# A change to a kernel

A Trainium2 kernel in raw Bass. Each change is traced through the code before it is run; then its result is given, and at the end why.

## The inputs

From the reference program:

~~~python
D_MODEL = 1024
BATCH = 1
SEQ = 512
DEPTH = 1
CHUNK = 64
Q_BLOCK = 128
GLA_HEADS = 4
GLA_DK = 128
GLA_DV = 256
GLA_RANK = 16
GLA_TAU = 16.0
GLA_QK = GLA_HEADS * GLA_DK
GLA_V = GLA_HEADS * GLA_DV
FOX_HEADS = 8
FOX_HD = 128
FOX_W = FOX_HEADS * FOX_HD
N_EXPERTS = 32
TOP_K = 4
D_FF = 1024
SWIGLU_LIMIT = 7.0
SWIGLU_ALPHA = 1.702
MOE_BLOCK = 128
LN_EPS = 1e-5
DEEPNORM_ALPHA = (2 * DEPTH) ** 0.25
DEEPNORM_BETA = (8 * DEPTH) ** -0.25
IN_SPLITS = (GLA_QK, GLA_QK, GLA_V, GLA_RANK, GLA_V, FOX_W, FOX_W, FOX_W, FOX_HEADS, D_MODEL, D_MODEL)
IN_COLS = sum(IN_SPLITS)
kernel_name = "gla_fox_gated_hybrid_moe_deepnorm"
_drawn_inputs = setup_inputs
def setup_inputs(seed: int = 0) -> dict:
    key = jax.random.key(seed)
    ks = jax.random.split(key, 24)
    L, D, E = DEPTH, D_MODEL, N_EXPERTS
    nrm = lambda k, shape: jax.random.normal(k, shape, jnp.float32)
    col_scale = np.ones((IN_COLS,), np.float32)
    off = 2 * GLA_QK
    col_scale[off:off + GLA_V] = DEEPNORM_BETA
    off = 2 * GLA_QK + GLA_V + GLA_RANK + GLA_V + 2 * FOX_W
    col_scale[off:off + FOX_W] = DEEPNORM_BETA
    w_in = nrm(ks[1], (L, D, IN_COLS)) * (D ** -0.5) * jnp.asarray(col_scale)
    return {
        "x": nrm(ks[0], (BATCH, SEQ, D)),
        "ln_in_g": 1.0 + 0.02 * nrm(ks[2], (D,)),
        "ln_in_b": 0.02 * nrm(ks[3], (D,)),
        "w_in": w_in,
        "w_gla_gate_up": nrm(ks[4], (L, GLA_RANK, GLA_QK)) * (GLA_RANK ** -0.5),
        "b_gla_gate": 1.0 + 0.5 * nrm(ks[5], (L, GLA_QK)),
        "g_gla_norm": 1.0 + 0.02 * nrm(ks[6], (L, GLA_DV)),
        "b_forget": 4.0 + 0.5 * nrm(ks[7], (L, FOX_HEADS)),
        "w_gla_proj": nrm(ks[8], (L, GLA_V, D)) * (GLA_V ** -0.5) * DEEPNORM_BETA,
        "w_fox_proj": nrm(ks[9], (L, FOX_W, D)) * (FOX_W ** -0.5) * DEEPNORM_BETA,
        "w_out": nrm(ks[10], (L, D, D)) * (D ** -0.5) * DEEPNORM_BETA,
        "ln_mix_g": 1.0 + 0.02 * nrm(ks[11], (L, D)),
        "ln_mix_b": 0.02 * nrm(ks[12], (L, D)),
        "w_router": nrm(ks[13], (L, D, E)) * (D ** -0.5),
        "b_router": 0.01 * nrm(ks[14], (L, E)),
        "w_gate_up": nrm(ks[15], (L, E, D, 2 * D_FF)) * (D ** -0.5) * DEEPNORM_BETA,
        "b_gate_up": 0.02 * nrm(ks[16], (L, E, 2 * D_FF)),
        "w_down": nrm(ks[17], (L, E, D_FF, D)) * (D_FF ** -0.5) * DEEPNORM_BETA,
        "b_down": 0.02 * nrm(ks[18], (L, E, D)),
        "ln_ffn_g": 1.0 + 0.02 * nrm(ks[19], (L, D)),
        "ln_ffn_b": 0.02 * nrm(ks[20], (L, D)),
    }
def setup_inputs(seed=0):
    import zlib
    import numpy as np
    out = dict(_drawn_inputs(seed))
    spreads = {}
    factors = {'w_gla_gate_up': 4.491,
     'g_gla_norm': 29.232,
     'b_forget': 57.112,
     'b_router': 6.92,
     'b_gate_up': 8.0,
     'b_down': 6.319,
     'ln_ffn_g': 8.042,
     'ln_ffn_b': 8.362,
     'w_fox_proj': 3.687}
    for name, (base, spread) in spreads.items():
        noise = np.random.default_rng([zlib.crc32(name.encode()), seed]).standard_normal(out[name].shape)
        drawn = base * np.exp(spread * noise) if base else spread * noise
        out[name] = __import__('jax').numpy.asarray(drawn.astype(out[name].dtype))
    for name, factor in factors.items():
        out[name] = (out[name] * factor).astype(out[name].dtype)
    return out
~~~

## The kernel

This version passes the check below. Parts that the changes do not touch are left out, as marked.

~~~python
import numpy as np
import concourse.bass as bass
from concourse import mybir
ALU = mybir.AluOpType
ACT = mybir.ActivationFunctionType
F32 = mybir.dt.float32
F32R = mybir.dt.float32r
BF16 = mybir.dt.bfloat16
I32 = mybir.dt.int32
U32 = mybir.dt.uint32
AX_X = mybir.AxisListType.X
P = 128
D = 1024
T = 512
TT = T // P
KT = D // P
# ... lines 17 to 22 left out
E = 32
TOPK = 4
FF = 1024
LIMIT, SLOPE = 7.0, 1.702
EPS = 1e-5
ALPHA = 2.0 ** 0.25
BIG = 4096.0
OVMAX = 16
# ... lines 31 to 42 left out
XRAW, XSPL = 6, 4
# ... lines 44 to 64 left out
GUC, DNC = KT, 4
# ... lines 66 to 71 left out
class Steps:
    def __init__(self, engine, sem, start):
        self.engine, self.sem, self.start, self.used = engine, sem, start, 0
    def link(self, instruction):
        self.used += 1
        instruction.then_inc(self.sem, 1)
        self.engine.wait_ge(self.sem, self.start + self.used)
    def mark(self, instruction):
        self.used += 1
        instruction.then_inc(self.sem, 1)
    def join(self):
        self.engine.wait_ge(self.sem, self.start + self.used)
def build(nc, a, out):
    base = -(-nc.sbuf_base // 128) * 128
    def at(name, kb, shape, dtype=F32):
        return nc.alloc_sbuf_tensor_at(name, shape, dtype, offset=base + int(kb * 1024))
# ... lines 88 to 122 left out
    bias_raw = at("bias_raw", 176, [P, 768])
    bias_hi = at("bias_hi", 179, [P, 768], F32R)
    bias_lo = at("bias_lo", 182, [P, 768], F32R)
    h2 = at("h2", 80, [P, TT, D])
# ... lines 127 to 150 stand in the diff
    raw2 = at("raw2", 128, [P, XRAW - RAW, CE])
    whi2 = at("whi2", 96, [P, CE], F32R)
    wlo2 = at("wlo2", 112, [P, CE], F32R)
    slots = at("slots", 124, [P, TT, P], F32R)
    xg = at("xg", 144, [P, D])
    xT_hi = at("xT_hi", 148, [P, KT, P], F32R)
    xT_lo = at("xT_lo", 152, [P, KT, P], F32R)
# ... lines 158 to 166 left out
    ident = at("ident", 192, [P, P])
    suffix = at("suffix", 192.5, [P, P])
    incl = at("incl", 193, [P, P])
    strict = at("strict", 193.5, [P, P])
    ones = at("ones", 194, [P, P])
# ... lines 172 to 174 left out
    iota = at("iota", 195.5, [P, T])
    w_rt = at("w_rt", 197.5, [P, KT, E])
# ... lines 177 to 180 left out
    b_rt = at("b_rt", 201.25, [P, E])
# ... lines 182 to 193 left out
    stats = vec(TT, 12)
    mv = vec(TT, 2)
    rstd = vec(TT)
# ... lines 197 to 204 left out
    tokcode = vec(TT)
    destcode = vec(TT, TOPK)
    queue = vec(4, 2)
    ovexp = vec(1)
    eps_c = vec(1)
    ovbase = vec(1)
    gidx = at("gidx", 202.75, [P, 1], U32)
    didx = at("didx", 202.875, [P, 1], U32)
    psA = nc.alloc_psum_tensor("psA", [P, 4, 512], F32)
    psX = nc.alloc_psum_tensor("psX", [P, 4, 512], F32)
    psD, psT = psX[:, 0:2, :], psX[:, 2:4, :]
# ... lines 216 to 222 left out
    S = nc.alloc_semaphore
    const_ready = S("const_ready")
# ... lines 225 to 243 left out
        S("ds_done"), S("st_ready"), S("go_done"), S("gsq_done"), S("gms_done"), S("gla_out"))
    f_done, f_evac, fneg_zero, fneg_hi, fneg_lo = (
        S("f_done"), S("f_evac"), S("fneg_zero"), S("fneg_hi"), S("fneg_lo"))
    at_score, at_max, at_exp, at_prob, at_turn, at_probT, at_out, at_evac = (
# ... lines 248 to 254 stand in the diff
    slot_ready, tab_done, tab_ready = S("slot_ready"), S("tab_done"), S("tab_ready")
    xg_in, xt_done, xT_hi_s, xT_lo_s = S("xg_in"), S("xt_done"), S("xT_hi_s"), S("xT_lo_s")
    tile_used = S("tile_used")
    bdn_scaled = S("bdn_scaled")
# ... lines 259 to 261 left out
    wo_done, wo_evac = S("wo_done"), S("wo_evac")
# ... lines 263 to 270 left out
    dve_seq, act_seq, fin_seq = S("dve_seq"), S("act_seq"), S("fin_seq")
    var_ready, std_ready, gsqrt_done = S("var_ready"), S("std_ready"), S("gsqrt_done")
# ... lines 273 to 310 left out
    def _(sp):
        for t in range(TT):
            sp.dma_start(xt[:, t, :], x_tiles[t]).then_inc(x_in[t], 16)
        sources = {n: a[n][0] for n in ("w_in", "w_gla_proj", "w_fox_proj", "w_out")}
        for c, (kind, j, source, col) in enumerate(DENSE):
            if c >= RAW:
                o = c - RAW
                sp.wait_ge(hi_ready, o + 1)
                sp.wait_ge(lo_ready, o + 1)
            src = sources[source].rearrange("(k p) c -> p k c", p=P)[:, :, col:col + CW]
            sp.dma_start(raw[:, c % RAW, :].rearrange("p (k c) -> p k c", k=KT), src).then_inc(raw_in[c % RAW], 16)
        def load_gu(e, c, slot):
            sp.dma_start(xraw(slot), w_gu[e, c * P:(c + 1) * P, :]).then_inc(raw_in[slot], 16)
        def load_dn(e, q, slot):
            src = w_dn[e, 2 * q * P:2 * (q + 1) * P, :].rearrange("(k p) c -> p k c", p=P)
            sp.dma_start(xraw(slot).rearrange("p (k c) -> p k c", k=2), src).then_inc(raw_in[slot], 16)
        def after(n):
# ... lines 328 to 334 stand in the diff
                after(c - XRAW)
            load_gu(0, c, c % XRAW)
        def body(i):
            for c in range(STEPC):
                after(tile_no(i, c) - XRAW)
                if c < GUC:
                    load_gu(i, c, tile_slot(c))
                else:
                    load_dn(i - 1, c - GUC, tile_slot(c))
# ... lines 344 to 348 left out
        sp.wait_ge(routed, 1)
# ... lines 350 to 359 left out
        sp.wait_ge(fin_ready, 1)
        for t in range(TT):
            sp.dma_start(yrows[:, t, :], y_tiles[t]).then_inc(yrows_in[t], 16)
        for t in range(TT):
            sp.wait_ge(fin_ready, t + 2)
            sp.dma_start(out_tiles[t], h2[:, t, :]).then_inc(fin_out, 16)
        sp.wait_ge(fin_out, 16 * TT)
    @block.gpsimd
    def _(pool):
# ... lines 369 to 383 left out
        marks.mark(g.iota(tokcode, [[P, TT]], base=-int(BIG), channel_multiplier=1,
                          allow_small_or_imprecise_dtypes=True))
# ... lines 386 to 407 left out
        build.const_total = marks.used
# ... lines 409 to 418 left out
        for t in range(TT):
            g.dma_start(h2[:, t, :], h_tiles[t]).then_inc(h_back, 16)
        g.dma_start(lnmix_g[:], bcast(a["ln_mix_g"][0])).then_inc(lnmix_in, 16)
        g.dma_start(lnmix_b[:], bcast(a["ln_mix_b"][0])).then_inc(lnmix_in, 16)
        pool.wait_ge(h2_norm, 1)
# ... lines 424 to 430 stand in the diff
        token_bound, row_bound = pool.to_reg(T - 1), pool.to_reg(T * TOPK - 1)
        def gather(tables, turned):
            pool.wait_ge(tab_ready, tables)
            if turned is not None:
                pool.wait_ge(xt_done, turned)
            pool.sem_inc(gathers, 1)
            g.indirect_dma_start(xg[:], None, h2_dram, bass.IndirectOffsetOnAxis(ap=gidx[:, 0:1], axis=0),
                                 bounds_check=token_bound, oob_is_err=False).then_inc(xg_in, 16)
# ... lines 439 to 452 left out
        pool.wait_ge(routed, 1)
# ... lines 454 to 479 left out
    def _(act):
        s_ = nc.scalar
        seq = Steps(act, act_seq, 0)
        act.dma_start(lnin_g[:], bcast(a["ln_in_g"])).then_inc(lnin_in, 16)
        act.dma_start(lnin_b[:], bcast(a["ln_in_b"])).then_inc(lnin_in, 16)
        def dense_hi(c):
# ... lines 486 to 488 left out
            s_.copy(whi[:, c % SPL, :], raw[:, c % RAW, :]).then_inc(hi_ready, 1)
        def h_hi(t):
            act.wait_ge(h_turned, t + 1)
            ps = psX[:, 2 * (t % 2):2 * (t % 2) + 2, :].rearrange("p b (k c) -> p (b k) c", k=4)
            s_.copy(hT_hi[:, :, t * P:(t + 1) * P], ps).then_inc(hT_hi_s, 1)
        def std(n):
            act.wait_ge(var_ready, n + 1)
            t = n % TT
            s_.activation(rstd[:, t:t + 1], mv[:, t, 1:2], ACT.Sqrt, bias=eps_c).then_inc(std_ready, 1)
# ... lines 498 to 557 left out
        def hook(s):
# ... lines 559 to 585 left out
            if GLA0 <= s < GLA0 + 3 * GH and (s - GLA0) % 3 == 2:
                h = (s - GLA0) // 3
                act.wait_ge(gms_done, h + 1)
                s_.activation(orstd[:], psX[:, 2, :], ACT.Sqrt, bias=eps_c).then_inc(gsqrt_done, 1)
            if s == FSLOT:
                act.wait_ge(f_done, 1)
                s_.copy(fcum, psX[:, 0, 0:TT * FH].rearrange("p (t h) -> p t h", t=TT)).then_inc(f_evac, 1)
                act.wait_ge(fneg_zero, 1)
                s_.activation(fneg[0:FH], psX[0:FH, 1, :], ACT.Copy, scale=-1.0)
                s_.activation(ftmp[32:32 + FH], psX[32:32 + FH, 1, :], ACT.Copy, scale=-1.0).then_inc(fneg_hi, 1)
            q = s - ATT0
            if 2 <= q < ATT_SLOTS + 2:
                for b, (h, t) in enumerate(attention_tiles(q - 2)):
                    act.wait_ge(at_out, 2 * (q - 2) + b + 1)
                    s_.copy(foxT[:, h, t * P:(t + 1) * P], psX[:, 2 + b, 0:P]).then_inc(at_evac, 1)
            if 0 <= q < ATT_SLOTS:
                for b, (h, t) in enumerate(attention_tiles(q)):
                    act.wait_ge(at_max, 2 * q + b + 1)
                    row = probs[:, b, 0:P * (t + 1)]
                    s_.activation(row, row, ACT.Exp, bias=snmax[:, b:b + 1],
                                  accum_out=ssum[:, b:b + 1]).then_inc(at_exp, 1)
            if 1 <= q < ATT_SLOTS + 1:
                for b, (h, t) in enumerate(attention_tiles(q - 1)):
                    act.wait_ge(at_turn, 2 * (q - 1) + b + 1)
                    n = P * (t + 1)
                    s_.copy(probsT[:, b, 0:n], psX[:, 2 + b, 0:n]).then_inc(at_probT, 1)
            if GRS0 <= s < GRS0 + 4:
# ... lines 613 to 616 left out
                s_.copy(gr_hi[:, pair, :], gr[:, pair, :]).then_inc(gr_hi_s, 1)
# ... lines 618 to 624 left out
        for u in range(4):
            pair = slice(2 * u, 2 * u + 2)
            s_.copy(hT_hi[:, pair, :], foxT[:, pair, :]).then_inc(fox_hi, 1)
        for c in range(NPROJ + 2, NCD):
            dense_hi(c)
        def mix_high(i):
            act.wait_ge(dve_half, 2 * (NCD - NPROJ) - KT + i + 1)
            s_.copy(mix_hi[:, i, :], mix[:, i, :]).then_inc(mix_hi_s, 1)
        for i in range(4):
            mix_high(i)
        for j in range(4):
            raw_wait(act, NCD + j)
            act.wait_ge(half_done, 2 * (NCD - SPL + j // 2 + 1))
            s_.copy(wo_high(j), raw[:, (NCD + j) % RAW, :]).then_inc(wo_hi_s, 1)
            if j == 1:
                mix_high(4)
                mix_high(5)
        mix_high(6)
        mix_high(7)
        def tile_hi(slot, uses, n, c):
# ... lines 645 to 667 stand in the diff
            ps = psT.rearrange("p b (k c) -> p (b k) c", k=4)
            s_.copy(dst[:], ps).then_inc(sem, 1)
        def silu(i):
            act.wait_ge(gate_min, i + 1)
            s_.activation(act_t[:], gate_t[:], ACT.Silu, scale=SLOPE).then_inc(silu_done, 1)
        def y_evac(i, free):
            act.wait_ge(dn_done, i + 1)
            act.wait_ge(tab_ready, free)
            s_.activation(y_t[:], psD.rearrange("p b c -> p (b c)"), ACT.Copy,
                          scale=queue[:, 0, 1:2]).then_inc(y_ready, 1)
# ... lines 678 to 695 left out
        act.wait_ge(routed, 1)
# ... lines 697 to 710 left out
    def _(dve):
        v = nc.vector
        seq = Steps(dve, dve_seq, 0)
        def norm_stats(t, row, chain):
            chain.mark(v.bn_stats(stats[:, t, 0:6], row[:, 0:512]))
            chain.link(v.bn_stats(stats[:, t, 6:12], row[:, 512:1024]))
            v.bn_aggr(mv[:, t, :], stats[:, t, :]).then_inc(var_ready, 1)
        def norm_apply(n, t, row, gain, offset, chain):
            dve.wait_ge(std_ready, n + 1)
            chain.link(v.reciprocal(rstd[:, t:t + 1], rstd[:, t:t + 1]))
            chain.link(v.scalar_tensor_tensor(row, row, mv[:, t, 0:1], gain, ALU.subtract, ALU.mult))
            return v.scalar_tensor_tensor(row, row, rstd[:, t:t + 1], offset, ALU.mult, ALU.add)
        def dense_lo(c):
            dve.wait_ge(hi_ready, c + 1)
            v.tensor_tensor(wlo[:, c % SPL, :], raw[:, c % RAW, :], whi[:, c % SPL, :].bitcast(F32),
                            ALU.subtract).then_inc(lo_ready, 1)
        def h_lo(t):
            dve.wait_ge(hT_hi_s, t + 1)
            ps = psX[:, 2 * (t % 2):2 * (t % 2) + 2, :].rearrange("p b (k c) -> p (b k) c", k=4)
            cols = slice(t * P, (t + 1) * P)
# ... lines 731 to 751 left out
        def hook(s):
# ... lines 753 to 798 left out
            if s == FSLOT:
# ... lines 800 to 803 left out
                v.scalar_tensor_tensor(fneg[rows], psX[rows, 1, :], -1.0, ftmp[rows].bitcast(F32), ALU.mult,
                                       ALU.subtract).then_inc(fneg_lo, 1)
            q = s - ATT0
            if 0 <= q < ATT_SLOTS:
                for b, (h, t) in enumerate(attention_tiles(q)):
# ... lines 809 to 815 left out
                    v.tensor_scalar(snmax[:, b:b + 1], smax[:, b:b + 1], -1.0, None, ALU.mult).then_inc(at_max, 1)
                for b, (h, t) in enumerate(attention_tiles(q)):
# ... lines 818 to 820 left out
                    v.tensor_scalar(probs[:, b, 0:n], probs[:, b, 0:n], srec[:, b:b + 1], None,
                                    ALU.mult).then_inc(at_prob, 1)
            if GRS0 <= s < GRS0 + 4:
                dve.wait_ge(gr_hi_s, s - GRS0 + 1)
                pair = slice(2 * (s - GRS0), 2 * (s - GRS0) + 2)
                v.tensor_tensor(gr_lo[:, pair, :], gr[:, pair, :], gr_hi[:, pair, :].bitcast(F32),
                                ALU.subtract).then_inc(gr_lo_s, 1)
# ... lines 828 to 831 left out
        for u in range(4):
            dve.wait_ge(fox_hi, u + 1)
            pair = slice(2 * u, 2 * u + 2)
            v.tensor_tensor(foxT_lo[:, pair, :], foxT[:, pair, :], hT_hi[:, pair, :].bitcast(F32),
                            ALU.subtract).then_inc(fox_lo, 1)
        def mix_low(i):
            dve.wait_ge(mix_hi_s, i + 1)
            v.tensor_tensor(mix_lo[:, i, :], mix[:, i, :], mix_hi[:, i, :].bitcast(F32),
                            ALU.subtract).then_inc(mix_lo_s, 1)
        for c in range(NPROJ, NCD):
# ... lines 842 to 844 left out
            else:
                for jj in (2 * (c + 2 - NCD), 2 * (c + 2 - NCD) + 1):
                    dve.wait_ge(wo_hi_s, jj + 1)
                    slot = (NCD + jj) % RAW
                    v.tensor_tensor(raw_lo[:, slot, :], raw[:, slot, :], wo_high(jj).bitcast(F32),
                                    ALU.subtract).then_inc(wo_lo_s, 1)
            for half in range(2):
                i = 2 * j + half
                bank = 2 * (c % 2) + half
                dve.wait_ge(half_done, 2 * c + half + 1)
                if kind == "gp":
                    ins = v.tensor_tensor(mix[:, i, :], mix[:, i, :], psA[:, bank, :], ALU.mult)
                else:
                    seq.link(v.tensor_tensor(szf[:, i, :], szf[:, i, :], psA[:, bank, :], ALU.mult))
                    ins = v.tensor_tensor(mix[:, i, :], mix[:, i, :], szf[:, i, :], ALU.add)
                ins.then_inc(dve_half, 1)
                if kind == "fp" and i >= 1:
                    mix_low(i - 1)
# ... lines 863 to 929 stand in the diff
            ins.then_inc(slot_ready, 1)
        def shift_queue(chain):
            chain.join()
            chain.link(v.tensor_copy(queue[:, 0, :], queue[:, 1, :]))
            chain.link(v.tensor_copy(queue[:, 1, :], queue[:, 2, :]))
# ... lines 935 to 957 stand in the diff
            v.tensor_tensor(lo[:], ps, hi[:].bitcast(F32), ALU.subtract).then_inc(sem, 1)
        def swiglu_in(i):
            dve.wait_ge(gu_done, i + 1)
            v.tensor_scalar(gate_t[:], psA[:, 0:2, :].rearrange("p b c -> p (b c)"), LIMIT, None,
                            ALU.min).then_inc(gate_min, 1)
            v.tensor_scalar(up_t[:], psA[:, 2:4, :].rearrange("p b c -> p (b c)"), LIMIT, -LIMIT, ALU.min,
                            ALU.max).then_inc(up_ev, 1)
        def swiglu_out(i):
# ... lines 966 to 980 stand in the diff
            step_lo(1, c)
        swiglu_in(0)
        turned_lo(xT_hi_s, 2, xT_hi, xT_lo, xT_lo_s)
        swiglu_out(0)
        turned_lo(aT_hi_s, 1, aT_hi, aT_lo, aT_lo_s)
        seq.join()
        start = seq.used
        def body(i, chain):
            slot_rows(bass.ds(i + 2, 1), iota[:, 0:P])
# ... lines 990 to 1011 left out
        seq.used = start + body_used * (E - 1)
        dve.wait_ge(y_out, 16 * (E - 1))
        shift_queue(seq)
        v.tensor_scalar(didx[:], queue[:, 0, 0:1], BIG, None, ALU.add).then_inc(tab_ready, 1)
        start = seq.used
        count = dve.value_load(ovtab[0:1, 2 * OVMAX:2 * OVMAX + 1], min_val=0, max_val=OVMAX)
        with dve.If(count > 0):
            with dve.Fori(0, count) as j:
# ... lines 1020 to 1028 left out
                v.tensor_scalar(gidx[:], psD[:, 0, 0:1], BIG, None, ALU.add).then_inc(tab_ready, 1)
# ... lines 1030 to 1045 left out
        for t in range(TT):
            dve.wait_ge(yrows_in[t], 16)
            row = h2[:, t, :]
# ... lines 1049 to 1060 left out
    def _(pe):
        mm = nc.tensor.matmul
# ... lines 1063 to 1067 left out
        def turn(dst, src, done):
            for k in range(KT):
                ins = nc.tensor.transpose(dst[:, k // 4, (k % 4) * P:(k % 4 + 1) * P], src[:, k * P:(k + 1) * P],
                                          ident[:])
            ins.then_inc(done, 1)
# ... lines 1073 to 1118 left out
        def hook(s):
# ... lines 1120 to 1177 left out
            if s == FSLOT:
                pe.wait_ge(lsf_ready, 1)
                pe.wait_ge(gla_out, GH)
                for t in range(TT):
                    for u in range(t + 1):
                        tri = incl if u == t else ones
                        mm(psX[:, 0, t * FH:(t + 1) * FH], tri[:], lsf[:, u, :], start=u == 0, stop=u == t)
                for r in range(2):
                    for t in range(TT):
                        for u in range(t + 1):
                            tri = incl if u == t else ones
# ... lines 1189 to 1199 left out
            if 0 <= q < ATT_SLOTS:
# ... lines 1201 to 1205 left out
                for b, (h, t) in enumerate(attention_tiles(q)):
# ... lines 1207 to 1212 left out
                    mm(psX[:, b, t * P:n], ident_b[:], negmask[:], start=False, stop=True).then_inc(at_score, 1)
            if 1 <= q < ATT_SLOTS + 1:
                for b, (h, t) in enumerate(attention_tiles(q - 1)):
# ... lines 1216 to 1218 left out
                    for u in range(t + 1):
                        ins = nc.tensor.transpose(psX[:, 2 + b, u * P:(u + 1) * P], probs[:, b, u * P:(u + 1) * P],
                                                  ident[:])
                    ins.then_inc(at_turn, 1)
        for c in range(NCD):
            for half in range(2):
# ... lines 1225 to 1239 stand in the diff
                dst = psA[:, 2 * (t % 2) + j // 2, (j % 2) * CW:(j % 2 + 1) * CW]
                for k in range(KT):
                    if t == 0 and j == 0:
                        pe.wait_ge(mix_lo_s, k + 1)
# ... lines 1244 to 1284 stand in the diff
        def gate_up(n, c):
            tile_ready(n)
            hi, lo = xsplit(c)
            for b in range(4):
                cols = slice(b * 512, (b + 1) * 512)
                ins = passes(psA[:, b, :], (xT_hi[:, c, :], xT_lo[:, c, :]), (hi[:, cols], lo[:, cols]), c == 0, False)
# ... lines 1291 to 1297 left out
        def down(n, c, q):
            tile_ready(n)
            hi, lo = xsplit(c)
            for kk in range(2):
                k = 2 * q + kk
                for b in range(2):
                    cols = slice(kk * D + b * 512, kk * D + (b + 1) * 512)
# ... lines 1305 to 1313 left out
        def turn_x(x):
            pe.wait_ge(xg_in, 16 * (x + 1))
            turn(psT, xg, xt_done)
        def turn_a(i, x):
            pe.wait_ge(act_ready, i + 1)
            pe.wait_ge(xT_lo_s, x + 1)
            turn(psT, act_t, aturn_done)
        def split_ready(hi_sem, lo_sem, n):
# ... lines 1322 to 1333 stand in the diff
        gate_up_bias(0)
        turn_x(1)
        turn_a(0, 1)
        def body(i):
            split_ready(xT_hi_s, xT_lo_s, i + 1)
            pe.wait_ge(up_ev, i)
            for c in range(GUC):
                gate_up(tile_no(i, c), c)
                if c == GUC - 2:
                    pe.wait_ge(tab_ready, i + 2)
                    if not (isinstance(i, int) and i == 1):
                        pe.wait_ge(y_ready, i - 1)
                    table(i + 2, bass.ds(i + 2, 1))
            gate_up_bias(i)
            split_ready(aT_hi_s, aT_lo_s, i)
            turn_x(i + 1)
            pe.wait_ge(tab_ready, i + 3)
            for q in range(DNC):
# ... lines 1352 to 1357 stand in the diff
        split_ready(aT_hi_s, aT_lo_s, E)
        pe.wait_ge(y_ready, E - 1)
        for q in range(DNC):
            down(tile_no(E, q), q, q)
        down_bias(E - 1)
        count = pe.value_load(ovtab[0:1, 2 * OVMAX:2 * OVMAX + 1], min_val=0, max_val=OVMAX)
        with pe.If(count > 0):
            with pe.Fori(0, count) as j:
                e = pe.value_load(ovtab[0:1, bass.ds(j, 1)], min_val=0, max_val=E - 1)
# ... lines 1367 to 1405 left out
~~~

## The check

Each version is built for the chip and then run in the instruction-level simulator with its race detector on. The run must end, and the outputs must be finite and agree with the reference within bounds. A version can fail by a data race, a semaphore race, a deadlock, NaN or inf, wrong values, a read of memory that it has not written, or a refusal by the build. The simulator fills memory that was never written with NaN and refuses most reads of bytes that still belong to an earlier tile.

## Change 1, to the kernel above

~~~diff
--- before.py
+++ after.py
@@ -127,24 +127,25 @@
     lnmix_g = at("lnmix_g", 160, [P, D])
     lnmix_b = at("lnmix_b", 164, [P, D])
     h2T = at("h2T", 128, [P, KT, T])
-    posm = at("posm", 104, [P, TT, E + 2])
-    vals = at("vals", 105, [P, TT, E + 2, 4], F32R)
-    gval = at("gval", 126, [P, TT, E])
-    dval = at("dval", 126.5, [P, TT, E])
-    logits = at("logits", 112, [P, TT, E])
-    top_v = at("top_v", 113, [P, TT, 8])
-    top_i = at("top_i", 113.25, [P, TT, 8], U32)
-    top_f = at("top_f", 113.5, [P, TT, 8])
-    gate_e = at("gate_e", 113.75, [P, TT, TOPK])
-    gate_s = at("gate_s", 114, [P, TT])
-    gate_r = at("gate_r", 114.25, [P, TT])
-    gates = at("gates", 114.5, [P, TT, TOPK])
-    hot = at("hot", 115, [P, 3, TT, E, TOPK])
-    member3 = at("member3", 121, [P, TT, 3 * E])
-    posb = at("posb", 122.5, [P, TT, E])
-    ovflag = at("ovflag", 123, [3 * E, 1])
-    ovpre = at("ovpre", 123.25, [3 * E, 1])
-    ovhot = at("ovhot", 123.5, [3 * E, OVMAX])
+    posm = at("posm", 188, [P, TT, E + 2])
+    vals = at("vals", 189, [P, TT, E + 2, 4], F32R)
+    gval = at("gval", 168, [P, TT, E])
+    dval = at("dval", 168.5, [P, TT, E])
+    posb = at("posb", 169, [P, TT, E])
+    member3 = at("member3", 169.5, [P, TT, 3 * E])
+    ovflag = at("ovflag", 171, [3 * E, 1])
+    ovpre = at("ovpre", 171.125, [3 * E, 1])
+    ovhot = at("ovhot", 171.25, [3 * E, OVMAX])
+    top_v = at("top_v", 171.5, [P, TT, 8])
+    top_i = at("top_i", 171.625, [P, TT, 8], U32)
+    top_f = at("top_f", 171.75, [P, TT, 8])
+    gate_e = at("gate_e", 171.875, [P, TT, TOPK])
+    hot = at("hot", 176, [P, 2, 3, E, TOPK])
+    logitsT = at("logitsT", 179, [E, P])
+    logits = at("logits", 179.5, [P, TT, E])
+    gate_s = at("gate_s", 187, [P, TT])
+    gate_r = at("gate_r", 187.125, [P, TT])
+    gates = at("gates", 187.25, [P, TT, TOPK])
     ovtab = at("ovtab", 108, [1, 2 * OVMAX + 1], I32)
     lnffn_g = at("lnffn_g", 120, [P, D])
     lnffn_b = at("lnffn_b", 172, [P, D])
@@ -248,7 +249,10 @@
         S("at_score"), S("at_max"), S("at_exp"), S("at_prob"), S("at_turn"), S("at_probT"),
         S("at_out"), S("at_evac"))
     h2_norm, h2_turned, h2T_evac, h2_out = S("h2_norm"), S("h2_turned"), S("h2T_evac"), S("h2_out")
-    lg_done, ge_in, ge_exp = S("lg_done"), S("ge_in"), S("ge_exp")
+    lg_done, lg_out, lg_turned = S("lg_done"), S("lg_out"), S("lg_turned")
+    ge_in, ge_exp = S("ge_in"), S("ge_exp")
+    counts_in, early_slots, tok_done, vals_ready = S("counts_in"), S("early_slots"), S("tok_done"), S("vals_ready")
+    counts_done = S("counts_done")
     mem_ready, pos_done, flag_ready, pre_done, ovhot_ready, ovlist_done, routed = (
         S("mem_ready"), S("pos_done"), S("flag_ready"), S("pre_done"), S("ovhot_ready"),
         S("ovlist_done"), S("routed"))
@@ -328,7 +332,7 @@
             sp.wait_ge(lo_ready, NCD + n + 1)
         for c in range(GUC):
             if c < RAW:
-                sp.wait_ge(wo_done, TT)
+                sp.wait_ge(wo_done, 2 * TT)
             elif c < XRAW:
                 sp.wait_ge(lg_done, TT)
             else:
@@ -424,7 +428,7 @@
         pool.wait_ge(bias_out, 64)
         g.memset(xg[:], 0.0).then_inc(const_ready, 1)
         for t in range(TT):
-            pool.wait_ge(h2_norm, t + 1)
+            pool.wait_ge(h2_norm, 2 * (t + 1))
             g.dma_start(h2_tiles[t], h2[:, t, :]).then_inc(h2_out, 16)
         pool.wait_ge(h2_out, 16 * TT)
         pool.wait_ge(const_ready, build.const_total + 1)
@@ -645,23 +649,38 @@
             xraw_wait(act, slot, uses)
             if isinstance(n, int) and n < XSPL:
                 if n == 0:
-                    act.wait_ge(wo_done, TT)
+                    act.wait_ge(wo_done, 2 * TT)
             else:
                 act.wait_ge(tile_used, n - XSPL + 1)
             s_.copy(xsplit(c)[0], xraw(slot)).then_inc(hi_ready, 1)
         def step_hi(i, c):
             tile_hi(tile_slot(c), tile_uses(i, c), tile_no(i, c), c)
+        def h2_turned_out(t):
+            for half in range(2):
+                act.wait_ge(h2_turned, 2 * t + half + 1)
+                ps = psX[:, 2 + half, :].rearrange("p (k c) -> p k c", k=4)
+                s_.copy(h2T[:, 4 * half:4 * half + 4, t * P:(t + 1) * P], ps).then_inc(h2T_evac, 1)
+        def logits_out(t):
+            act.wait_ge(lg_done, t + 1)
+            if t >= 1:
+                act.wait_ge(lg_turned, t)
+            s_.copy(logitsT[:], psX[0:E, 0, 0:P]).then_inc(lg_out, 1)
+        def gate_exp(t):
+            act.wait_ge(ge_in, t + 1)
+            s_.activation(gate_e[:, t, :], gate_e[:, t, :], ACT.Exp).then_inc(ge_exp, 1)
+        std(TT)
         for t in range(TT - 1):
-            std(TT + t)
-        for t in range(TT):
-            if t == TT - 2:
-                std(2 * TT - 1)
-            act.wait_ge(h2_turned, t + 1)
-            ps = psX[:, 2 * (t % 2):2 * (t % 2) + 2, :].rearrange("p b (k c) -> p (b k) c", k=4)
-            s_.copy(h2T[:, :, t * P:(t + 1) * P], ps).then_inc(h2T_evac, 1)
-        act.wait_ge(ge_in, 1)
-        s_.activation(gate_e[:], gate_e[:], ACT.Exp).then_inc(ge_exp, 1)
-        for c in range(XSPL):
+            h2_turned_out(t)
+            std(TT + t + 1)
+            logits_out(t)
+            if t < TT - 2:
+                gate_exp(t)
+        h2_turned_out(TT - 1)
+        gate_exp(TT - 2)
+        logits_out(TT - 1)
+        tile_hi(0, 1, 0, 0)
+        gate_exp(TT - 1)
+        for c in range(1, XSPL):
             tile_hi(c, 1, c, c)
         def turned_hi(done, count, dst, sem):
             act.wait_ge(done, count)
@@ -863,67 +882,91 @@
         mix_low(KT - 1)
         dve.wait_ge(h_back, 16 * TT)
         dve.wait_ge(lnmix_in, 32)
-        for t in range(TT + 1):
-            if t < TT:
-                dve.wait_ge(wo_done, t + 1)
-                product = psA[:, 2 * (t % 2):2 * (t % 2) + 2, :].rearrange("p b c -> p (b c)")
-                v.scalar_tensor_tensor(h2[:, t, :], h2[:, t, :], ALPHA, product, ALU.mult,
+        seq.mark(v.memset(vals[:].bitcast(F32), 0.0))
+        seq.mark(v.memset(posm[:], -1.0))
+        def mix_norm(t):
+            for half in range(2):
+                cols = slice(512 * half, 512 * (half + 1))
+                dve.wait_ge(wo_done, 2 * t + half + 1)
+                v.scalar_tensor_tensor(h2[:, t, cols], h2[:, t, cols], ALPHA, psA[:, 2 * (t % 2) + half, :], ALU.mult,
                                        ALU.add).then_inc(wo_evac, 1)
-                dve.wait_ge(wo_evac, t + 1)
-                norm_stats(t, h2[:, t, :], seq)
-            if t >= 1:
-                norm_apply(TT + t - 1, t - 1, h2[:, t - 1, :], lnmix_g[:], lnmix_b[:], seq).then_inc(h2_norm, 1)
+                dve.wait_ge(wo_evac, 2 * t + half + 1)
+                seq.mark(v.bn_stats(stats[:, t, 6 * half:6 * half + 6], h2[:, t, cols]))
+            seq.join()
+            v.bn_aggr(mv[:, t, :], stats[:, t, :]).then_inc(var_ready, 1)
+            dve.wait_ge(std_ready, TT + t + 1)
+            seq.link(v.reciprocal(rstd[:, t:t + 1], rstd[:, t:t + 1]))
+            for half in range(2):
+                cols = slice(512 * half, 512 * (half + 1))
+                row = h2[:, t, cols]
+                seq.link(v.scalar_tensor_tensor(row, row, mv[:, t, 0:1], lnmix_g[:, cols], ALU.subtract, ALU.mult))
+                v.scalar_tensor_tensor(row, row, rstd[:, t:t + 1], lnmix_b[:, cols], ALU.mult,
+                                       ALU.add).then_inc(h2_norm, 1)
+        shape = [P, E, TOPK]
+        def choose(t):
+            dve.wait_ge(lg_turned, t + 1)
+            seq.link(v.tensor_tensor(logits[:, t, :], psX[:, 1, t * E:(t + 1) * E], b_rt[:], ALU.add))
+            seq.link(v.max(top_v[:, t, :], logits[:, t, :]))
+            seq.mark(v.max_index(top_i[:, t, :], top_v[:, t, :], logits[:, t, :]))
+            v.tensor_scalar(gate_e[:, t, :], top_v[:, t, 0:TOPK], top_v[:, t, 0:1], None,
+                            ALU.subtract).then_inc(ge_in, 1)
+            seq.join()
+            seq.link(v.tensor_copy(top_f[:, t, :], top_i[:, t, :]))
+            seq.link(v.tensor_tensor(hot[:, t % 2, 0], iota[:, 0:E].unsqueeze(2).broadcast_to(shape),
+                                     top_f[:, t, 0:TOPK].unsqueeze(1).broadcast_to(shape), ALU.is_equal))
+            v.tensor_reduce(member3[:, t, 0:E], hot[:, t % 2, 0], AX_X, ALU.add).then_inc(mem_ready, 1)
+            dve.wait_ge(mem_ready, t + 1)
+            seq.mark(v.tensor_scalar(vals[:, t, 0:E, 0], member3[:, t, 0:E], tokcode[:, t:t + 1], None, ALU.mult))
+            seq.mark(v.tensor_scalar(posb[:, t, :], member3[:, t, 0:E], BIG, -BIG, ALU.mult, ALU.add))
+        def weigh(t):
+            dve.wait_ge(ge_exp, t + 1)
+            seq.mark(v.tensor_tensor(hot[:, t % 2, 1], hot[:, t % 2, 0],
+                                     destcode[:, t, :].unsqueeze(1).broadcast_to(shape), ALU.mult))
+            seq.link(v.tensor_reduce(gate_s[:, t:t + 1], gate_e[:, t, :], AX_X, ALU.add))
+            seq.link(v.reciprocal(gate_r[:, t:t + 1], gate_s[:, t:t + 1]))
+            seq.link(v.tensor_scalar(gates[:, t, :], gate_e[:, t, :], gate_r[:, t:t + 1], 1.0 / SLOPE, ALU.mult,
+                                     ALU.mult))
+            seq.link(v.tensor_tensor(hot[:, t % 2, 2], hot[:, t % 2, 0],
+                                     gates[:, t, :].unsqueeze(1).broadcast_to(shape), ALU.mult))
+            seq.mark(v.tensor_reduce(dval[:, t, :], hot[:, t % 2, 1], AX_X, ALU.add))
+            seq.link(v.tensor_reduce(gval[:, t, :], hot[:, t % 2, 2], AX_X, ALU.add))
+            seq.mark(v.tensor_copy(vals[:, t, 0:E, 1], dval[:, t, :]))
+            seq.link(v.tensor_copy(vals[:, t, 0:E, 2], gval[:, t, :]))
+            return v.tensor_tensor(vals[:, t, 0:E, 3], gval[:, t, :], vals[:, t, 0:E, 2].bitcast(F32), ALU.subtract)
+        def place(t):
+            dve.wait_ge(pos_done, t + 1)
+            seq.link(v.tensor_tensor(posm[:, t, 0:E], posb[:, t, :], psX[:, 1, P + t * E:P + (t + 1) * E], ALU.add))
+            return v.tensor_scalar(slots[:, t, :], iota[:, 0:P], posm[:, t, 0:1], None, ALU.is_equal)
+        dve.wait_ge(const_ready, build.const_total)
+        mix_norm(0)
+        mix_norm(1)
+        choose(0)
+        seq.mark(weigh(0))
+        mix_norm(2)
+        choose(1)
+        seq.mark(weigh(1))
+        mix_norm(3)
+        choose(2)
+        seq.mark(place(0))
+        seq.mark(place(1))
+        seq.join()
+        place(2).then_inc(early_slots, 1)
+        choose(3)
+        seq.join()
+        place(3).then_inc(slot_ready, 1)
+        dve.wait_ge(tok_done, 1)
+        v.tensor_scalar(gidx[:], psD[:, 0, 0:1], BIG, None, ALU.add).then_inc(tab_ready, 1)
+        seq.mark(weigh(2))
+        weigh(3).then_inc(vals_ready, 1)
+        seq.mark(v.memset(queue, 0.0))
+        v.tensor_copy(member3[:, :, E:2 * E], member3[:, :, 0:E])
+        v.tensor_copy(member3[:, :, 2 * E:3 * E], member3[:, :, 0:E]).then_inc(counts_in, 1)
         def tile_lo(slot, n, c):
             dve.wait_ge(hi_ready, NCD + n + 1)
             hi, lo = xsplit(c)
             v.tensor_tensor(lo, xraw(slot), hi.bitcast(F32), ALU.subtract).then_inc(lo_ready, 1)
         def step_lo(i, c):
             tile_lo(tile_slot(c), tile_no(i, c), c)
-        dve.wait_ge(wo_done, TT)
-        seq.mark(v.memset(vals[:].bitcast(F32), 0.0))
-        seq.mark(v.memset(posm[:], -1.0))
-        dve.wait_ge(lg_done, TT)
-        for t in range(TT):
-            seq.mark(v.tensor_tensor(logits[:, t, :], psA[:, 0, t * E:(t + 1) * E], b_rt[:], ALU.add))
-        seq.join()
-        for t in range(TT):
-            seq.mark(v.max(top_v[:, t, :], logits[:, t, :]))
-        seq.join()
-        for t in range(TT):
-            seq.mark(v.max_index(top_i[:, t, :], top_v[:, t, :], logits[:, t, :]))
-            last = v.tensor_scalar(gate_e[:, t, :], top_v[:, t, 0:TOPK], top_v[:, t, 0:1], None, ALU.subtract)
-        last.then_inc(ge_in, 1)
-        seq.join()
-        seq.link(v.tensor_copy(top_f[:], top_i[:]))
-        dve.wait_ge(ge_exp, 1)
-        seq.link(v.tensor_reduce(gate_s[:], gate_e[:], AX_X, ALU.add))
-        seq.link(v.reciprocal(gate_r[:], gate_s[:]))
-        for t in range(TT):
-            seq.mark(v.tensor_scalar(gates[:, t, :], gate_e[:, t, :], gate_r[:, t:t + 1], 1.0 / SLOPE, ALU.mult,
-                                     ALU.mult))
-        seq.join()
-        dve.wait_ge(const_ready, build.const_total)
-        shape = [P, TT, E, TOPK]
-        seq.link(v.tensor_tensor(hot[:, 0], iota[:, 0:E].unsqueeze(1).unsqueeze(3).broadcast_to(shape),
-                                 top_f[:, :, 0:TOPK].unsqueeze(2).broadcast_to(shape), ALU.is_equal))
-        seq.mark(v.tensor_tensor(hot[:, 1], hot[:, 0], destcode.unsqueeze(2).broadcast_to(shape), ALU.mult))
-        seq.mark(v.tensor_tensor(hot[:, 2], hot[:, 0], gates[:].unsqueeze(2).broadcast_to(shape), ALU.mult))
-        seq.link(v.tensor_reduce(member3[:, :, 0:E], hot[:, 0], AX_X, ALU.add))
-        v.tensor_copy(member3[:, :, E:2 * E], member3[:, :, 0:E])
-        v.tensor_copy(member3[:, :, 2 * E:3 * E], member3[:, :, 0:E]).then_inc(mem_ready, 1)
-        seq.link(v.tensor_reduce(dval[:], hot[:, 1], AX_X, ALU.add))
-        seq.mark(v.tensor_copy(vals[:, :, 0:E, 1], dval[:]))
-        seq.link(v.tensor_reduce(gval[:], hot[:, 2], AX_X, ALU.add))
-        seq.link(v.tensor_copy(vals[:, :, 0:E, 2], gval[:]))
-        seq.mark(v.tensor_tensor(vals[:, :, 0:E, 3], gval[:], vals[:, :, 0:E, 2].bitcast(F32), ALU.subtract))
-        for t in range(TT):
-            seq.mark(v.tensor_scalar(vals[:, t, 0:E, 0], member3[:, t, 0:E], tokcode[:, t:t + 1], None, ALU.mult))
-        seq.link(v.tensor_scalar(posb[:], member3[:, :, 0:E], BIG, -BIG, ALU.mult, ALU.add))
-        tile_lo(0, 0, 0)
-        tile_lo(1, 1, 1)
-        dve.wait_ge(pos_done, 1)
-        seq.link(v.tensor_tensor(posm[:, :, 0:E], posb[:],
-                                 psA[:, 1, 0:TT * E].rearrange("p (t e) -> p t e", t=TT), ALU.add))
         def slot_rows(e, rows):
             for t in range(TT):
                 ins = v.tensor_scalar(slots[:, t, :], rows, posm[:, t, e], None, ALU.is_equal)
@@ -935,23 +978,13 @@
             chain.link(v.tensor_copy(queue[:, 2, :], queue[:, 3, :]))
         def take_table(x, chain):
             dve.wait_ge(tab_done, x + 1)
-            if not (isinstance(x, int) and x == 0):
-                dve.wait_ge(xg_in, 16 * x)
             chain.mark(v.tensor_reduce(queue[:, 3, 1:2], psD[:, 0, 2:4], AX_X, ALU.add))
             chain.link(v.tensor_copy(queue[:, 3, 0:1], psD[:, 0, 1:2]))
+            if isinstance(x, int) and x == 0:
+                return
+            dve.wait_ge(xg_in, 16 * x)
             chain.mark(v.tensor_scalar(didx[:], queue[:, 0, 0:1], BIG, None, ALU.add))
             v.tensor_scalar(gidx[:], psD[:, 0, 0:1], BIG, None, ALU.add).then_inc(tab_ready, 1)
-        slot_rows(slice(0, 1), iota[:, 0:P])
-        seq.link(v.memset(queue, 0.0))
-        take_table(0, seq)
-        seq.link(v.tensor_scalar(ovflag[:], psA[0:3 * E, 2, 0:1], ovbase[0:3 * E], None, ALU.is_gt))
-        v.tensor_copy(ovpre[:], ovflag[:]).then_inc(flag_ready, 1)
-        dve.wait_ge(pre_done, 1)
-        seq.link(v.tensor_copy(ovpre[:], psA[0:3 * E, 2, 1:2]))
-        v.tensor_scalar(ovhot[:], iota[0:3 * E, 0:OVMAX], ovpre[:], ovflag[:], ALU.is_equal,
-                        ALU.mult).then_inc(ovhot_ready, 1)
-        dve.wait_ge(ovlist_done, 1)
-        v.tensor_copy(ovtab[:], psA[0:1, 3, 0:2 * OVMAX + 1]).then_inc(routed, 1)
         def turned_lo(hi_sem, count, hi, lo, sem):
             dve.wait_ge(hi_sem, count)
             ps = psT.rearrange("p b (k c) -> p (b k) c", k=4)
@@ -966,15 +999,30 @@
             dve.wait_ge(silu_done, i + 1)
             dve.wait_ge(up_ev, i + 1)
             v.scalar_tensor_tensor(act_t[:], up_t[:], 1.0, act_t[:], ALU.add, ALU.mult).then_inc(act_ready, 1)
+        tile_lo(0, 0, 0)
+        turned_lo(xT_hi_s, 1, xT_hi, xT_lo, xT_lo_s)
+        tile_lo(1, 1, 1)
+        take_table(0, seq)
+        seq.join()
+        slot_rows(slice(1, 2), iota[:, 0:P])
         tile_lo(2, 2, 2)
-        turned_lo(xT_hi_s, 1, xT_hi, xT_lo, xT_lo_s)
+        dve.wait_ge(counts_done, 1)
+        seq.link(v.tensor_scalar(ovflag[:], psX[0:3 * E, 1, 256:257], ovbase[0:3 * E], None, ALU.is_gt))
+        v.tensor_copy(ovpre[:], ovflag[:]).then_inc(flag_ready, 1)
         tile_lo(3, 3, 3)
-        slot_rows(slice(1, 2), iota[:, 0:P])
         shift_queue(seq)
         take_table(1, seq)
         slot_rows(slice(2, 3), iota[:, 0:P])
-        for c in range(XSPL, GUC):
-            tile_lo(c % XRAW, c, c)
+        tile_lo(4, 4, 4)
+        dve.wait_ge(pre_done, 1)
+        seq.link(v.tensor_copy(ovpre[:], psX[0:3 * E, 1, 257:258]))
+        v.tensor_scalar(ovhot[:], iota[0:3 * E, 0:OVMAX], ovpre[:], ovflag[:], ALU.is_equal,
+                        ALU.mult).then_inc(ovhot_ready, 1)
+        tile_lo(5, 5, 5)
+        tile_lo(0, 6, 6)
+        dve.wait_ge(ovlist_done, 1)
+        v.tensor_copy(ovtab[:], psX[0:1, 1, 260:260 + 2 * OVMAX + 1]).then_inc(routed, 1)
+        tile_lo(1, 7, 7)
         shift_queue(seq)
         take_table(2, seq)
         for c in range(XSPL):
@@ -1225,15 +1273,37 @@
                 chunk_half(c, half)
                 hook(2 * c + half)
         def turn_h2(t):
-            pe.wait_ge(h2_norm, t + 1)
-            if t >= 2:
-                pe.wait_ge(h2T_evac, t - 1)
-            turn(psX[:, 2 * (t % 2):2 * (t % 2) + 2, :], h2[:, t, :], h2_turned)
+            for half in range(2):
+                pe.wait_ge(h2_norm, 2 * t + half + 1)
+                if t >= 1:
+                    pe.wait_ge(h2T_evac, 2 * (t - 1) + half + 1)
+                for k in range(4):
+                    cols = slice((4 * half + k) * P, (4 * half + k + 1) * P)
+                    ins = nc.tensor.transpose(psX[:, 2 + half, k * P:(k + 1) * P], h2[:, t, cols], ident[:])
+                ins.then_inc(h2_turned, 1)
+        def route(t):
+            if t >= 1:
+                pe.wait_ge(lg_out, t)
+            for k in range(KT):
+                if k % 4 == 0:
+                    pe.wait_ge(h2T_evac, 2 * t + k // 4 + 1)
+                ins = mm(psX[0:E, 0, 0:P], w_rt[:, k, :], h2T[:, k, t * P:(t + 1) * P], start=k == 0, stop=k == KT - 1)
+            ins.then_inc(lg_done, 1)
+        def turn_logits(t):
+            pe.wait_ge(lg_out, t + 1)
+            nc.tensor.transpose(psX[:, 1, t * E:(t + 1) * E], logitsT[:], ident[0:E, 0:E]).then_inc(lg_turned, 1)
+        def positions(t):
+            for u in range(t + 1):
+                if u == t:
+                    pe.wait_ge(mem_ready, t + 1)
+                tri = strict if u == t else ones
+                ins = mm(psX[:, 1, P + t * E:P + (t + 1) * E], tri[:], member3[:, u, 0:E], start=u == 0, stop=u == t)
+            ins.then_inc(pos_done, 1)
         pe.wait_ge(dve_half, 2 * (NCD - NPROJ))
         pe.wait_ge(wo_lo_s, 4)
         for t in range(TT):
             if t >= 2:
-                pe.wait_ge(wo_evac, t - 1)
+                pe.wait_ge(wo_evac, 2 * (t - 1))
             for j in range(4):
                 hi = wo_high(j).rearrange("p (k c) -> p k c", k=KT)
                 lo = raw_lo[:, (NCD + j) % RAW, :].rearrange("p (k c) -> p k c", k=KT)
@@ -1244,41 +1314,47 @@
                     tok = slice(t * P, (t + 1) * P)
                     ins = passes(dst, (mix_hi[:, k, tok], mix_lo[:, k, tok]), (hi[:, k, :], lo[:, k, :]),
                                  k == 0, k == KT - 1)
-            ins.then_inc(wo_done, 1)
-            if t >= 2:
-                turn_h2(t - 2)
-        turn_h2(TT - 2)
+                if j % 2 == 1:
+                    ins.then_inc(wo_done, 1)
+                if j == 0 and t >= 2:
+                    turn_logits(t - 2)
+                if j == 2 and t >= 1:
+                    turn_h2(t - 1)
+            if t >= 1:
+                route(t - 1)
+        turn_h2(TT - 1)
+        turn_logits(TT - 2)
+        positions(0)
+        positions(1)
+        route(TT - 1)
+        positions(2)
+        turn_logits(TT - 1)
+        positions(3)
+        pe.wait_ge(early_slots, 1)
         for t in range(TT):
-            if t == TT - 2:
-                turn_h2(TT - 1)
-            pe.wait_ge(h2T_evac, t + 1)
-            if t == 0:
-                pe.wait_ge(wo_evac, TT - 1)
-            for k in range(KT):
-                ins = mm(psA[:, 0, t * E:(t + 1) * E], h2T[:, k, t * P:(t + 1) * P], w_rt[:, k, :], start=k == 0,
-                         stop=k == KT - 1)
-            ins.then_inc(lg_done, 1)
-        pe.wait_ge(mem_ready, 1)
-        for t in range(TT):
-            for u in range(t + 1):
-                tri = strict if u == t else ones
-                mm(psA[:, 1, t * E:(t + 1) * E], tri[:], member3[:, u, 0:E], start=u == 0, stop=u == t)
-        for t in range(TT):
-            ins = mm(psA[0:3 * E, 2, 0:1], member3[:, t, :], ones[:, 0:1], start=t == 0, stop=t == TT - 1)
-        ins.then_inc(pos_done, 1)
+            if t == TT - 1:
+                pe.wait_ge(slot_ready, 1)
+            ins = mm(psD[:, 0, 0:2], slots[:, t, :], vals[:, t, 0, 0:2], start=t == 0, stop=t == TT - 1)
+        ins.then_inc(tok_done, 1)
         def table(x, e):
             pe.wait_ge(slot_ready, x + 1)
             for t in range(TT):
                 ins = mm(psD[:, 0, 0:4], slots[:, t, :], vals[:, t, e, :], start=t == 0, stop=t == TT - 1)
             ins.then_inc(tab_done, 1)
-        table(0, 0)
-        pe.wait_ge(flag_ready, 1)
-        mm(psA[0:3 * E, 2, 1:2], strict[0:3 * E, 0:3 * E], ovflag[:], start=True, stop=True).then_inc(pre_done, 1)
-        pe.wait_ge(ovhot_ready, 1)
-        mm(psA[0:1, 3, 0:OVMAX], ovexp[0:3 * E], ovhot[:], start=True, stop=True)
-        mm(psA[0:1, 3, OVMAX:2 * OVMAX], ovbase[0:3 * E], ovhot[:], start=True, stop=True)
-        mm(psA[0:1, 3, 2 * OVMAX:2 * OVMAX + 1], ovflag[:], ones[0:3 * E, 0:1], start=True,
-           stop=True).then_inc(ovlist_done, 1)
+        def overflow_counts():
+            pe.wait_ge(counts_in, 1)
+            for t in range(TT):
+                ins = mm(psX[0:3 * E, 1, 256:257], member3[:, t, :], ones[:, 0:1], start=t == 0, stop=t == TT - 1)
+            ins.then_inc(counts_done, 1)
+        def overflow_ranks():
+            pe.wait_ge(flag_ready, 1)
+            mm(psX[0:3 * E, 1, 257:258], strict[0:3 * E, 0:3 * E], ovflag[:], start=True, stop=True).then_inc(pre_done, 1)
+        def overflow_list():
+            pe.wait_ge(ovhot_ready, 1)
+            mm(psX[0:1, 1, 260:260 + OVMAX], ovexp[0:3 * E], ovhot[:], start=True, stop=True)
+            mm(psX[0:1, 1, 260 + OVMAX:260 + 2 * OVMAX], ovbase[0:3 * E], ovhot[:], start=True, stop=True)
+            mm(psX[0:1, 1, 260 + 2 * OVMAX:261 + 2 * OVMAX], ovflag[:], ones[0:3 * E, 0:1], start=True,
+               stop=True).then_inc(ovlist_done, 1)
         def tile_ready(n):
             pe.wait_ge(hi_ready, NCD + n + 1)
             pe.wait_ge(lo_ready, NCD + n + 1)
@@ -1322,12 +1398,19 @@
             pe.wait_ge(hi_sem, n)
             pe.wait_ge(lo_sem, n)
         turn_x(0)
+        pe.wait_ge(vals_ready, 1)
+        table(0, 0)
         split_ready(xT_hi_s, xT_lo_s, 1)
-        pe.wait_ge(routed, 1)
         for c in range(GUC):
             gate_up(c, c)
             if c == 0:
+                overflow_counts()
+            if c == 1:
                 table(1, 1)
+            if c == 3:
+                overflow_ranks()
+            if c == 5:
+                overflow_list()
             if c == GUC - 2:
                 pe.wait_ge(tab_ready, 2)
                 table(2, 2)
@@ -1352,6 +1435,7 @@
                 down(tile_no(i, GUC + q), GUC + q, q)
             down_bias(i - 1)
             turn_a(i, i + 1)
+        pe.wait_ge(routed, 1)
         body(1)
         with pe.Fori(2, E) as i:
             body(i)
~~~

### Trace

1. Diff in order.
 - Layout: routing buffers move from 104..126.5 KB to 168..171.75, 176..180 and 187..191.2; `hot` becomes a two-deep ring; `logitsT` is new.
 - Semaphores: `lg_out`, `lg_turned`, `counts_in`, `early_slots`, `tok_done`, `vals_ready`, `counts_done` are new.
 - SP and Pool: thresholds double for `wo_done` and `h2_norm`.
 - ACT: per-tile `h2_turned_out`, `logits_out`, `gate_exp`, and an earlier `tile_hi(0,...)`.
 - DVE: `mix_norm`, `choose`, `weigh`, `place`; overflow work is spread among `tile_lo` calls; `take_table(0)` returns early.
 - PE: half-tile `turn_h2`, `route` into psX bank 0, and `turn_logits`, `positions` and overflow in psX bank 1. The `routed` wait moves before `body(1)`.

2. Sizes. `posm` is 4*34*4 = 544 B from 188. `vals` is 2176 B from 189, ending at 191.125, below `ident` at 192. `hot` is 2*3*32*4*4 = 3072 B, 176 to 179. `logitsT` is 512 B to 179.5 and `logits` 512 B to 180. `member3` is 1536 B, 169.5 to 171. The new names do not overlap each other. `hot` and `logitsT` lie on `bias_raw` and `bias_hi`. The only printed wait on the bias stores is `pool.wait_ge(bias_out, 64)`. The remaining bias code and the later buffers in this range are left out, so that question stays open.

3. Half counts. PE increments `wo_done` at j = 1 and 3, so tile t gives 2t+1 and 2t+2, and the total is 8 = `2 * TT`. DVE reads bank 2*(t%2)+half while PE fills the other half's bank. At t=2, PE waits for `wo_evac` 2, which is both halves of tile 0. At t=3 it waits for 4. `h2_norm` ends at 8, and Pool's `2 * (t + 1)` takes both halves.

4. Can the first trips deadlock? ACT runs std(4), turned_out(0), std(5), logits_out(0), gate_exp(0). PE turns h2 tile 0 at t=1 j=2, after `h2_norm` 1 and 2, then routes it. std(5) needs mix_norm(1), which needs `wo_done` 4, and PE gives that before route(0). turn_logits(0) at t=2 j=0 needs `lg_out` 1, which is available. choose(0) follows, then `ge_in` 1 and `ge_exp` 1. weigh(0) ends and mix_norm(2) takes `wo_done` 5 and 6. No cycle.

5. Middle and last trips. ACT t=1: turned_out(1), std(6), logits_out(1), gate_exp(1). PE t=3 j=0: turn_logits(1) meets `lg_out` 2. ACT t=2: turned_out(2), std(7), logits_out(2). PE then runs turn_h2(3) after `h2_norm` 8, and turn_logits(2) after `lg_out` 3. choose(2) gives `ge_in` 3 and gate_exp(2) runs. route(3) gives `lg_done` 4, and turn_logits(3) feeds choose(3). This drains as well.

6. Is bank 1 free when turn_logits(1) writes it, given that choose(0) reads `psX[:, 1, 0:32]`? The write waits for `lg_out` 2. ACT issues that copy after std(6), whose `var_ready` comes from mix_norm(2). DVE issues mix_norm(2) after choose(0)'s linked read. Ordered. turn_logits(2) comes after choose(1) in the same way, through std(7).

7. The next bank 1 pair is on PE:
 `turn_logits(TT - 2)` / `positions(0)` / `positions(1)`.
 The transpose increments `lg_turned` to 3 and releases choose(2), which reads `psX[:, 1, 64:96]` over 128 partitions. positions(0) writes `psX[:, 1, 128:160]`, also over 128 partitions. Its wait is `mem_ready` 1, given by choose(0) long before. positions(1) waits for `mem_ready` 2, also past. What holds these matmuls behind the read by choose(2)? No printed wait does. `mem_ready` 3 comes after that read, but on PE only positions(2) waits for it.

8. Do the two meet in time? PE's turn_h2(3) needs the last `h2_norm` increment, from mix_norm(3), and choose(2) is the next DVE work, so DVE already stands at `lg_turned` 3. The transpose releases it while PE goes straight on to three matmuls. The columns are disjoint, but the bank and quadrants are the same. The Trainium skill's PSUM page says that TensorE writing while VectorE reads one bank and quadrant raises a collision even at disjoint columns, with wrong data for the reader.

9. More of the same. positions(2) waits for `mem_ready` 3 and writes bank 1 at 192:224. After `mem_ready` 3, DVE goes on to place(0) and place(1), which read bank 1 at 128:160 and 160:192. Their waits, `pos_done` 1 and 2, do not order positions(2) after them. turn_logits(3) likewise waits only for `lg_out` 4, not for place(0..2). positions(3) waits for `mem_ready` 4 and is safe against choose(3).

10. Accumulation state. Each positions group runs start to stop in PE order with no other bank 1 matmul inside. A start clears bits and not data, so finished columns survive. `psD` is psX banks 0 and 1. The token matmul uses bank 0 after logits_out(3), through `lg_out` 4. Numbers hold if collisions are not modelled.

11. Table path. `slots` rows are complete at place(3). The token matmul reads columns 0:2 of `vals`, set to zero by the memset or already filled. weigh(2) changes column 1 only after `tok_done`. `tab_ready` becomes 1 with `gidx`; take_table(0) adds none, and take_table(1) makes it 2, as PE expects at c=6. The next `gidx` write waits for `xg_in` 16. slot_rows(1) follows `tab_done` 1. Sound.

12. Overflow. counts after gate_up(0), then `flag_ready`, ranks after gate_up(3), `ovhot_ready`, list after gate_up(5). DVE issues tile_lo(3) after the flag and tile_lo(5) after `ovhot`, so no cycle forms. Each bank 1 write waits for the read before it. `pe.wait_ge(routed, 1)` comes before body(1), whose down matmuls use bank 1 of `psD`. `member3`'s last copy increments `counts_in` on an in-order engine.

13. Weighing. Thresholds, values and termination hold in the printed lines. The fault met first is the unordered bank 1 pair of step 7: choose(2)'s read beside positions(0) and positions(1), followed by those of step 9. The byte ranges are disjoint, so detection depends on bank-level checking. The unseen overlays from 168 to 192 KB add some risk of an ordinary race. The forecast is a PSUM bank conflict, reported as a data race.

Verdict before the run: it fails with a data race (chance of passing: 38 in 100).

### Result

The version failed with a data race.

~~~text
PsumBankConflict: PSUM bank conflict (core 0): DVE READ(psX) and the earlier PE WRITE(psX) both use PSUM bank 5, partitions 0-31, and nothing orders them: the earlier instruction is PE instruction #3320 and engine DVE is only synchronized with PE instructions through #3317.
Prior Instruction I-6788 :  PE Matmult wait:S[mem_ready]>=2 out=[dt.float32@psX_set+672:[[2048, 128], [1, 32]]] in=[dt.float32@member3_97_set+96:[[384, 128], [1, 32]], dt.float32@strict_133_set:[[128, 128], [1, 128]]] start_tensor_calc=False stop_tensor_calc=True tile_size=(128, 128) tile_position=(0, 0)  update:S[pos_done]++1
Current Instruction I-2534 : DVE TensorTensor wait:S[lg_turned]>=3 out=[dt.float32@logits_107_set+64:[[128, 128], [1, 32]]] in=[dt.float32@psX_set+576:[[2048, 128], [1, 32]], dt.float32@b_rt_144_set:[[32, 128], [1, 32]]] op=AluOpType.add  update:S[dve_seq]++1
~~~

## Trying a fix

Steps 7 and 9 found it: PE #3320 is `positions(1)` writing psX_set+672; DVE, synchronized only through #3317, reads +576 in `choose(2)`, both in bank 5. Order the step 9 pairs too; `memset(queue, 0.0)` likewise lacks a wait before `take_table(0)` overwrites its bytes.

~~~diff
--- before.py
+++ after.py
@@ -935,5 +935,5 @@
             return v.tensor_tensor(vals[:, t, 0:E, 3], gval[:, t, :], vals[:, t, 0:E, 2].bitcast(F32), ALU.subtract)
         def place(t):
-            dve.wait_ge(pos_done, t + 1)
+            dve.wait_ge(pos_done, max(t + 1, TT - 1))
             seq.link(v.tensor_tensor(posm[:, t, 0:E], posb[:, t, :], psX[:, 1, P + t * E:P + (t + 1) * E], ALU.add))
             return v.tensor_scalar(slots[:, t, :], iota[:, 0:P], posm[:, t, 0:1], None, ALU.is_equal)
@@ -959,5 +959,5 @@
         seq.mark(weigh(2))
         weigh(3).then_inc(vals_ready, 1)
-        seq.mark(v.memset(queue, 0.0))
+        seq.link(v.memset(queue, 0.0))
         v.tensor_copy(member3[:, :, E:2 * E], member3[:, :, 0:E])
         v.tensor_copy(member3[:, :, 2 * E:3 * E], member3[:, :, 0:E]).then_inc(counts_in, 1)
@@ -1324,12 +1324,12 @@
                 route(t - 1)
         turn_h2(TT - 1)
-        turn_logits(TT - 2)
         positions(0)
         positions(1)
+        turn_logits(TT - 2)
         route(TT - 1)
         positions(2)
+        pe.wait_ge(early_slots, 1)
         turn_logits(TT - 1)
         positions(3)
-        pe.wait_ge(early_slots, 1)
         for t in range(TT):
             if t == TT - 1:
~~~

`lg_turned` 3 now follows `positions(1)`, the early places wait for `pos_done` 3, and `turn_logits(3)` waits for `early_slots`, so each bank 5 write and read alternate in order. No cycle forms: `place(2)` needs only `positions(2)`, whose `mem_ready` 3 comes from `choose(2)`. The risk left is in unseen overlays and later overflow or Pool waits; the early routing buffers were already written without complaint. Chance of passing: 80 in 100.

The patched version failed with a data race.

~~~text
PsumBankConflict: PSUM bank conflict (core 0): DVE READ(psX) and the earlier PE WRITE(psX) both use PSUM bank 5, partitions 0-31, and nothing orders them: the earlier instruction is PE instruction #3330 and engine DVE is only synchronized with PE instructions through #3320. Two engines may not access one 2048-byte PSUM bank within the same 32-partition quadrant at the same time, reads included and whether or not their bytes overlap (here partitions 0-127 on PE and 0-127 on DVE): the bank is one single-ported RAM per partition and the hardware does not arbitrate. On trn2 the NEFF runs to completion and NRT reports TRAINIUM_NC_ERROR_TYPE_PSUM_COLLISION (NRT_EXEC_COMPLETED_WITH_ERR, code 1004), a colliding read can return corrupted data and a colliding Activation or DVE write is mostly dropped; measured for every pairing of a PE write, an Activation read or write and a DVE read or write in one block, clean across quadrants and across banks. Order the two with a semaphore wait, or put them on different banks. (neuron-cc's scheduler fences such pairs, in a pass concourse does not run; Til
~~~

### A second try, on top of the first

The first try's cause was right, but its patch fell short; the conflict with `positions(1)` is gone. DVE is synchronized through PE #3320, the moved `turn_logits(2)`, so the read is likely `choose(2)`'s; the message is cut before its instruction lines. Counting eight matmuls of `route(3)`, #3321 to #3328, #3330 is the u = 1 matmul of `positions(2)`. Its `mem_ready` 3 wait stands under `if u == t:`, before the third matmul only, so u = 0 and u = 1 write bank 5 while `choose(2)` may still read it. `positions(3)` has the same slip for u = 0 to 2 beside `choose(3)`, contrary to step 9. This repair holds the whole group behind `mem_ready` t + 1, so the wait moves before the loop. Both helpers are mended at that one place.

~~~diff
--- before.py
+++ after.py
@@ -1294,7 +1294,6 @@
             nc.tensor.transpose(psX[:, 1, t * E:(t + 1) * E], logitsT[:], ident[0:E, 0:E]).then_inc(lg_turned, 1)
         def positions(t):
+            pe.wait_ge(mem_ready, t + 1)
             for u in range(t + 1):
-                if u == t:
-                    pe.wait_ge(mem_ready, t + 1)
                 tri = strict if u == t else ones
                 ins = mm(psX[:, 1, P + t * E:P + (t + 1) * E], tri[:], member3[:, u, 0:E], start=u == 0, stop=u == t)
~~~

`mem_ready` t + 1 follows the linked read in `choose(t)`, so now every matmul of `positions(2)` and `positions(3)` starts after it. The other direction is held by `lg_turned` for `choose(2)` and by `pos_done` for `place`, and `early_slots` holds `turn_logits(3)` behind the reads of the early places. No deadlock is added: PE already needed the same counts, with nothing between that DVE awaits. The overflow groups wait before their first write. Unseen overlays and later counts remain the risk. Chance of passing: 83 in 100.

The patched version passed the check.

The run confirms that the detector finds no unordered pair left and that the outputs agree; the patched version was not run on a chip. It is a cure. The first try's "each bank 5 write and read alternate in order" was false for that patch, and the second try's "Both helpers" are two calls of the one helper `positions`. Given up: the overlap of `place(0)`, `place(1)` with `positions(2)`, of early position matmuls with `choose`, and of `turn_logits(3)` with the early places. No run tested the `memset` link alone.

## Why change 1 failed

The Trainium skill's PSUM page asks for an order between two engines on one bank and quadrant, even at disjoint columns. A wait inside a matmul group holds back only the matmuls issued after it. Before the change, logits and positions had separate `psA` banks, and one `mem_ready` wait stood ahead of every position matmul. On a chip, accesses that coincide raise `PSUM_COLLISION`, status 1004, with wrong data for the reader.

The trace in hindsight. The verdict was right; steps 7 and 8 decided it and named the pair. Step 9's pairs with `place` hold in the code, but it missed that `positions(2)` issues u = 0 and u = 1 before its wait for `mem_ready` 3, so they stood beside `choose(2)` as well. Its "safe against choose(3)" is false for u = 0 to 2 of `positions(3)`.

On recount `posm` is 544 B, `vals` 2176 B, `wo_done` ends at 8 and `tab_ready` reaches 2. Step 1 ends the old range at 126.5, though `dval` ran to 127 KB, and the first new range at 171.75, but `gate_e` starts at 171.875 KB and its 64 B end at 171.9375; nothing rested on either.

Step 11's "Sound" was too quick: `seq.mark(v.memset(queue, 0.0))` had no wait before `take_table(0, seq)` writes `queue[:, 3, ...]`. The patched version links it; what the checker makes of the unlinked pair was not run. Step 10's condition on modelling is settled, since the checker tracks banks. Step 2 rested on left-out bias code; the patched version keeps the same layout and passed the check.

To carry over. When a routing stage is split per tile and its small PSUM results are packed into one bank, check each PE write, down to the first matmul of each group, against the VectorE and ScalarE accesses to that bank in the same quadrants, whatever their columns; each pair must be ordered one way or the other. A wait already met by an earlier tile does not order a write behind a later read.
